# A change to a kernel

A Trainium2 kernel in raw Bass. Each change is traced through the code before it is run; then its result is given, and at the end why.

## The inputs

From the reference program:

~~~python
D_MODEL = 1024
BATCH = 1
SEQ = 128
DEPTH = 2
DEC_BATCH = 1
DEC_SEQ = 256
PAST_LEN = 128
GRID_W = 64
N_MIXERS = 2
N_HYENA_LAYERS = (DEPTH + 1) // 2
N_ATTN_LAYERS = DEPTH // 2
SHORT_CONV = 3
FILTER_HIDDEN = 64
N_BANDS = 16
POS_EMB_DIM = 1 + 2 * N_BANDS
DECAY_TARGET = 1e-2
FAST_DECAY_PCT = 0.3
SLOW_DECAY_PCT = 1.5
N_HEADS = 16
HEAD_DIM = D_MODEL // N_HEADS
WIN_ROWS = 8
WIN_COLS = 16
Q_BLOCK = 128
N_GROUPS = 4
EXPERTS_PER_GROUP = 4
N_EXPERTS = N_GROUPS * EXPERTS_PER_GROUP
TOP_K = 2
D_EXPERT = 512
DEEPNORM_ALPHA = (2 * DEPTH) ** 0.25
DEEPNORM_BETA = (8 * DEPTH) ** -0.25
LN_EPS = 1e-5
kernel_name = 'hybrid_hyena_natten_hmoe_diffusion_step'
~~~

The reference program's inputs, by name, type and shape:

~~~text
x_prompt: float32 [1, 128, 1024]
x_sample: float32 [1, 256, 1024]
cache_k: float32 [1, 1, 16, 128, 64]
cache_v: float32 [1, 1, 16, 128, 64]
c: float32 [1, 1024]
c_ctx: float32 [1024]
w_ada: float32 [2, 1024, 6144]
b_ada: float32 [2, 6144]
ln_g: float32 [2, 2, 1024]
ln_b: float32 [2, 2, 1024]
hy_w_in: float32 [1, 1024, 3072]
hy_b_in: float32 [1, 3072]
hy_conv_w: float32 [1, 3, 3072]
hy_conv_b: float32 [1, 3072]
hy_f_w1: float32 [1, 33, 64]
hy_f_b1: float32 [1, 64]
hy_f_w2: float32 [1, 64, 64]
hy_f_b2: float32 [1, 64]
hy_f_w3: float32 [1, 64, 2048]
hy_f_freq: float32 [1, 64]
hy_decay: float32 [1, 2048]
hy_d: float32 [1, 1024]
hy_w_out: float32 [1, 1024, 1024]
hy_b_out: float32 [1, 1024]
na_w_qkv: float32 [1, 1024, 3072]
na_b_qkv: float32 [1, 3072]
na_rpb: float32 [1, 16, 15, 31]
na_w_out: float32 [1, 1024, 1024]
na_b_out: float32 [1, 1024]
moe_w_group: float32 [2, 1024, 4]
moe_b_group: float32 [2, 4]
moe_w_expert: float32 [2, 1024, 16]
moe_b_expert: float32 [2, 16]
moe_w_up: float32 [2, 16, 1024, 1024]
moe_w_down: float32 [2, 16, 512, 1024]
~~~

## The kernel

This version passes the check below. Parts that the changes do not touch are left out, as marked.

~~~python
import itertools
import math
from contextlib import ExitStack
import numpy as np
import concourse.bass as bass
from concourse import mybir
D = 1024
KT = D // 128
PROMPT, SAMPLE = 128, 256
TOK = PROMPT + SAMPLE
TT = TOK // 128
COND = [0, 1, 1]
DEPTH = 2
HEADS, DH = 16, 64
# ... lines 15 to 19 left out
SLOT_TOK = 32
MAX_NB = TOK // SLOT_TOK
MAX_BLOCKS = 2 * TOK // SLOT_TOK + EXPERTS
FH, FEAT = 64, 33
ALPHA = (2 * DEPTH) ** 0.25
LN_EPS = 1e-5
PAD = TOK + 3
SEQ_AT = [(0, PROMPT, 1), (PROMPT, TOK, PROMPT + 2)]
TILE_AT = [1, PROMPT + 2, PROMPT + 2 + 128]
NEG = -1.0e30
RING = 6
EXTRA = 5
ADA_W, IN_W, OUT_W, QKV_W = 12, 6, 2, 6
MOE_W = 3 * EXPERTS
COND_SEG = [("cond0", 0, 0), ("cond1", 0, 1), ("cond2", 0, 2), ("cond3", 0, 3), ("cond4", 0, 11),
            ("cond5", 1, 0), ("cond6", 1, 1), ("cond7", 1, 2), ("cond8", 1, 3)]
DOTS = [[4, 5, 6, 7, 8, 9, 10], [4, 5, 6, 7, 8, 9, 10, 11]]
# ... lines 37 to 44 stand in the diff
def place_weights():
    free, held, last, loads = list(range(RING)), [], {}, {}
    for name in LOAD_ORDER:
        n = PIECES.get(name, 1)
        W_AT[name] = len(W_SLOT)
        if name.startswith("moe"):
            turn = free + [RING + 1, RING + 2, RING, RING + 3, RING + 4]
            slots = [turn[s % len(turn)] for s in range(MOE_W)]
            free = [s for s in slots[-len(turn):] if s < RING]
        else:
            slots = []
            for _ in range(n):
                slots.append(free.pop(0))
                (held if name.startswith("sb") else free).append(slots[-1])
            if name in LAST_DOTS:
                free.append(held.pop())
        for slot in slots:
            loads[slot] = loads.get(slot, 0) + 1
            W_SLOT.append(slot)
            W_COUNT.append(loads[slot])
            W_PREV.append(last.get(slot))
            last[slot] = len(W_SLOT) - 1
place_weights()
def ending(l):
    return [(f"out{l}_00", 1), (f"out{l}_01", 1), (f"out{l}_10", 1), (f"xf{l}_0", 2), (f"out{l}_11", 1), (f"logit{l}_0", 1), (f"tok{l}_0", 2),
            (f"out{l}_20", 1), (f"xf{l}_1", 2), (f"out{l}_21", 1), (f"logit{l}_1", 1), (f"tok{l}_1", 2),
            (f"gf{l}", 1), (f"xf{l}_2", 2), (f"logit{l}_2", 1), (f"tok{l}_2", 2), (f"rank{l}", 1)]
G_AT = {}
_at = 0
for _name, _n in [("mlp0", 1), ("decay0", 1), ("decay1", 1), ("mlp1", 1), ("decay2", 1), ("decay3", 1),
                  ("cond0", 1), ("filt0", 4), ("cond0_sum", 1), ("cond1", 1), ("filt1", 4), ("cond1_sum", 1),
                  ("cond2", 1), ("filt2", 4), ("cond2_sum", 1), ("cond3", 1), ("cond3_sum", 1), ("xm0", 8),
                  *[p for s in range(IN_W) for p in ((f"in_{s}", 4), *([(f"filtK{q}", 4) for q in range(3)] if s == 0 else []))
                    if s < 5],
# ... lines 79 to 85 stand in the diff
def bank_of(g):
    if g in APART:
        return APART[g]
    shift = 0
    for first, fixed, bank in (("out0_00", "xf0_2", 4), ("xm1_0", "xm1_0", 0), ("out1_00", "xf1_2", 4)):
        if g >= G_AT[first]:
            shift = bank - G_AT[fixed] % 8
    return (g + shift) % 8
V_ADA, V_CC, V_CS, V_BQK = 0, 96, 104, 112
V_BIN, V_CW, V_CB = 128, 152, 224
V_LNG, V_LNB = 248, 280
V_COLS = 312
MLP_W1, MLP_W2, MLP_COL = TOK, TOK + FH, TOK + 3 * FH
MLP_COLS = MLP_COL + 3
DFT_COLS = 2560
MC_TRI, MC_ONES, MC_PREF = 0, 128, 256
# ... lines 102 to 144 left out
def side_by_side(A, feat, cols):
# ... lines 146 to 152 left out
    for half in range(2):
        mlp[0:FH, MLP_W2 + half * FH:MLP_W2 + (half + 1) * FH] = A["hy_f_w2"][0]
# ... lines 155 to 171 left out
def build(nc, A, y_prompt, y_sample, new_k, new_v):
# ... lines 173 to 177 left out
    with ctx:
# ... lines 179 to 181 left out
        RA = RING * 16384
        RX0 = RA + 12288 + 12384
        RTOK = RX0 + 12384
        RK = RTOK + 12288
        RM = RK + 24576
# ... lines 187 to 190 left out
        hT = at("hT", [128, KT, TOK], RA)
# ... lines 192 to 210 left out
        tok = at("tok", [128, TT, D], RTOK)
# ... lines 212 to 237 left out
        bv = at("bv", [128, D], RM + 8192)
# ... lines 239 to 303 left out
        ps = [ctx.enter_context(nc.psum_tensor(f"bank{i}", [128, 512], f32)) for i in range(8)]
# ... lines 305 to 308 left out
        group_ready = sem("group_ready")
        evacuated = [sem(f"evacuated{b}") for b in range(8)]
        first_in, x_in, filt_in, rows_in, rows_moe_in, moe_in, att_in, dft_in = (
            sem(n) for n in ("first_in", "x_in", "filt_in", "rows_in", "rows_moe_in", "moe_in", "att_in", "dft_in"))
# ... lines 313 to 351 left out
        def bank_spans(t):
            if t < 2:
                return [(bank_at(t, o), slice(256 * o, 256 * o + 256)) for o in range(4)]
            return [(ps[6 + h][:, :], slice(512 * h, 512 * h + 512)) for h in range(2)]
        def w_view(i, k, n):
            return ring[W_SLOT[i]][:, :].rearrange("p (k n) -> p k n", k=k)
        def cond_rows(l):
            return ring[W_SLOT[W_AT[f"sb{l}"]]]
        def wait_weights(eng, i):
            eng.wait_ge(w_loaded[W_SLOT[i]], 16 * W_COUNT[i])
        def wait_group(eng, g):
            eng.wait_ge(group_ready, g + 1)
        def wait_evacuated(eng, g):
            eng.wait_ge(evacuated[g % 8], g // 8 + 1)
# ... lines 366 to 369 left out
        def _(sp):
            def last_group(j):
                for seg, _, _ in COND_SEG:
                    if j == W_AT[seg]:
                        return G_AT[seg]
                for l in range(DEPTH):
                    if 0 <= j - W_AT[f"out{l}"] < OUT_W:
                        return G_AT[f"out{l}_2{j - W_AT[f'out{l}']}"]
                for s in range(IN_W):
                    if j == W_AT[f"in_{s}"]:
                        return G_AT[f"in_{s}"] + 3
                for s in range(QKV_W):
                    if j == W_AT[f"qkv_{s}"]:
                        return G_AT["qk"] + 4 * s + 3 if s < 4 else G_AT["v"] + TT * (s - 4) + TT - 1
            def wait_slot_free(i):
# ... lines 385 to 387 left out
                for l in range(DEPTH):
                    m = W_AT[f"moe{l}"]
# ... lines 390 to 392 left out
                    if j == W_AT[f"sb{l}"]:
                        sp.wait_ge(dot_done, len(DOTS[0]) + l * len(DOTS[1]))
                        return
                    for r, n in enumerate(DOTS[l]):
                        if j == W_AT[f"dot{l}_{n}"]:
                            sp.wait_ge(dot_done, l * len(DOTS[0]) + r + 1)
                            return
                sp.wait_ge(group_ready, last_group(j) + 1)
            def load(i, src, k):
                wait_slot_free(i)
                sp.dma_start(w_view(i, k, 4096 // k), src.rearrange("(k p) n -> p k n", p=128)
# ... lines 404 to 411 left out
            def experts(l):
                up, down = A["moe_w_up"][l], A["moe_w_down"][l]
                first = W_AT[f"moe{l}"]
                def piece(i, src):
                    sp.dma_start(w_view(i, 4, 1024), src.rearrange("o (k p) n -> p (o k) n", p=128)
                                 ).then_inc(w_loaded[W_SLOT[i]], 16)
                S = moe_sems[l]
                def wait_used(i):
                    e, c = divmod(i, 3)
# ... lines 421 to 425 left out
                for i in range(MOE_W):
                    e, c = divmod(i, 3)
# ... lines 428 to 431 left out
                    if e < FIRST:
                        who = slice(e, e + 1)
# ... lines 434 to 440 left out
                    elif i == RING or i == RING + 1:
                        sp.wait_ge(group_ready, G_AT[f"out{l}_21"] + 1)
                        if l == 1:
                            sp.wait_ge(kv_out, 32)
                    elif i == RING + 2:
                        sp.wait_ge(group_ready, G_AT[f"tok{l}_2"] + 2)
# ... lines 447 to 459 left out
            def cond(k):
                seg, l, n = COND_SEG[k]
                load(W_AT[seg], A["w_ada"][l][:, n * 512:(n + 1) * 512], 8)
            def load_named(name):
# ... lines 464 to 466 left out
                elif name == "in_0":
                    i = W_AT[name]
                    wait_slot_free(i)
                    for b, landed in enumerate((in0_half, w_loaded[W_SLOT[i]])):
                        sp.dma_start(w_view(i, 8, 512)[:, 4 * b:4 * b + 4, :],
                                     A["hy_w_in"][0][512 * b:512 * b + 512, 0:512].rearrange("(k p) n -> p k n", p=128)).then_inc(landed, 16)
                elif kind == "in":
                    load(W_AT[name], A["hy_w_in"][0][:, int(n) * 512:(int(n) + 1) * 512], 8)
                elif kind == "qkv":
                    load(W_AT[name], A["na_w_qkv"][0][:, int(n) * 512:(int(n) + 1) * 512], 8)
                elif kind.startswith("dot"):
                    l = int(kind[3:])
                    r = 512 * (int(n) - DOTS[l][0])
                    load(W_AT[name], A[f"k_ada{l}"][r:r + 512, :], 4)
                else:
                    i = W_AT[name]
# ... lines 483 to 487 left out
            sp.dma_start(dabs[0:1, :], bass.AP(A["hy_decay"].tensor, A["hy_decay"].offset, [[0, 1], [1, 2 * D]])).then_inc(dabs_in, 16)
            for d in range(2):
                sp.dma_start(fw3[d * FH:(d + 1) * FH, :], A["hy_f_w3"][0][:, d * D:(d + 1) * D]).then_inc(filt_in, 16)
            cond(0)
            cond(1)
            cond(2)
            cond(3)
            sp.dma_start(x[:, 0, :], A["x_prompt"][0]).then_inc(x_in, 16)
            sp.dma_start(x[:, 1:3, :], A["x_sample"][0].rearrange("(t p) d -> p t d", p=128)).then_inc(x_in, 16)
            for name in LOAD_ORDER[LOAD_ORDER.index("in_0"):LOAD_ORDER.index("out0")]:
                load_named(name)
                if name == "in_0":
                    sp.dma_start(dft[:], A["k_dft"]).then_inc(dft_in, 16)
                    sp.wait_ge(group_ready, G_AT["decay3"] + 1)
                    sp.dma_start(skip[:], bass.AP(A["hy_d"].tensor, A["hy_d"].offset, [[0, 128], [1, D]])).then_inc(dft_in, 16)
            for s in range(OUT_W):
# ... lines 504 to 510 stand in the diff
                load(W_AT["out1"] + s, A["na_w_out"][0][:, s * 512:(s + 1) * 512], 8)
            experts(1)
            rows_after_experts(1)
            for h in range(2):
                hs = slice(h * 512, (h + 1) * 512)
                sp.wait_ge(ln_done, 3 * TT + 1 + h)
                sp.dma_start(y_sample[0, 128:256, hs], x[:, 2, hs]).then_inc(y_out, 16)
            for h in range(2):
                hs = slice(h * 512, (h + 1) * 512)
                sp.wait_ge(prompt_done, h + 1)
                sp.dma_start(y_prompt[0, :, hs], x[:, 0, hs]).then_inc(y_out, 16)
            for h in range(2):
                hs = slice(h * 512, (h + 1) * 512)
                sp.wait_ge(ln_done, 3 * TT + 3 + h)
                sp.dma_start(y_sample[0, 0:128, hs], x[:, 1, hs]).then_inc(y_out, 16)
            sp.wait_ge(y_out, 96)
        @block.gpsimd
        def _(pool):
            def row_to_all(dst, src, n):
                return pool.dma_start(dst, bass.AP(src.tensor, src.offset, [[0, 128], [1, n]]))
            for n in range(6):
                t, h = divmod(n, 2)
# ... lines 533 to 539 left out
            for n in range(6):
                h, q = divmod(n, 3)
                hs = slice(h * 512, (h + 1) * 512)
                for r in range(2 if n < 5 else 1):
                    pool.wait_ge(tmp_ready, 2 * n + r + 1)
                    nc.gpsimd.tensor_tensor(Y[:, q, r, hs], Y[:, q, r, hs], ytmp[n % 2][:, r, :], (ALU.subtract, ALU.add)[r]
# ... lines 546 to 551 left out
            def moe_side(l):
# ... lines 553 to 563 left out
                for t in range(TT):
                    for h in range(2):
                        wait_evacuated(pool, G_AT[f"tok{l}_{t}"] + h)
                    pool.dma_start(token_rows[l][512 * t:512 * t + 512, :].rearrange("(p j) n -> p (j n)", j=4), tok[:, t, :]
# ... lines 568 to 595 left out
                load_group(1, slice(1, 2), 1)
                load_group(2, slice(2, 3), 0)
                pool.wait_ge(nb_ready, l + 1)
                pool.wait_ge(evacuated[G_AT[f"gf{l}"] % 8], G_AT[f"gf{l}"] // 8 + 1)
# ... lines 600 to 609 left out
            pool.wait_ge(group_ready, G_AT["inv"] + KT)
# ... lines 611 to 613 left out
            pool.dma_start(kctxT[:], A["cache_kT"].rearrange("(k p) t -> p k t", p=128)).then_inc(att_in, 16)
            pool.dma_start(vctx[:].rearrange("t (h d) -> t h d", d=DH),
                           A["cache_v"][0, 0].rearrange("h t d -> t h d")).then_inc(att_in, 16)
            row_to_all(bv[:], A["na_b_qkv"][:, 2 * D:3 * D], D).then_inc(att_in, 16)
# ... lines 618 to 630 left out
            for h in range(2):
                hs = slice(h * 512, (h + 1) * 512)
                pool.wait_ge(norm_done, 2 * TT * 3 + h + 1)
                nc.gpsimd.tensor_tensor(x[:, 0, hs], x[:, 0, hs], rows_moe[:, 1, hs], ALU.mult).then_inc(prompt_scaled, 1)
                pool.wait_ge(prompt_scaled, h + 1)
                nc.gpsimd.tensor_tensor(x[:, 0, hs], x[:, 0, hs], rows_moe[:, 2, hs], ALU.add).then_inc(prompt_done, 1)
        @block.tensor
        def _(pe):
            def bank(g):
                if g >= 8:
                    wait_evacuated(pe, g - 8)
                return ps[bank_of(g)]
            def mm(out, lhsT, rhs, first=True, last=True):
                return nc.tensor.matmul(out, lhsT, rhs, start=first, stop=last)
            def cond_rows_of(k):
                name, l, n0 = COND_SEG[k]
                i = W_AT[name]
                out = bank(G_AT[name])
                wait_weights(pe, i)
                w = w_view(i, 8, 512)
                for j in range(KT):
                    q = slice(32 * (j % 4), 32 * (j % 4) + 32)
                    last = mm(out[q, :], scond[:, j, :], w[:, j, :], j < 4, j >= 4)
                last.then_inc(group_ready, 1)
            def cond_sum_of(k):
                name, l, n0 = COND_SEG[k]
                out = bank(G_AT[f"{name}_sum"])
                wait_evacuated(pe, G_AT[name])
                for f in range(4):
                    last = mm(out[:, 2 * f:2 * f + 2], arow_at[l][:, n0 % 2, f * 128:(f + 1) * 128], cond_sum[:])
                last.then_inc(group_ready, 1)
            def gates(name, l, first_col, conds=(0, 1)):
                for c in conds:
                    for h in range(2):
                        g = G_AT[name] + 2 * (c - conds[0]) + h
                        out = bank(g)
                        for j in range(4):
                            col = mod[l][:, first_col + 4 * h + j, c:c + 1]
                            last = mm(out[:, j * 128:(j + 1) * 128], col.to_broadcast([128, 128]), ident[:])
                        last.then_inc(group_ready, 1)
            def transpose_tiles(name, src, count):
                for j in range(count):
                    out = bank(G_AT[name] + j)
                    for t in range(TT):
                        last = nc.tensor.transpose(out[:, t * 128:(t + 1) * 128], src[:, t, j * 128:(j + 1) * 128], ident[:])
                    last.then_inc(group_ready, 1)
            def turn_tile(name, src, t):
                for h in range(2):
                    out = bank(G_AT[name] + h)
                    for j in range(4):
                        last = nc.tensor.transpose(out[:, j * 128:(j + 1) * 128], src(4 * h + j, t), ident[:])
                    last.then_inc(group_ready, 1)
            def x_block(j, t):
                return x[:, t, j * 128:(j + 1) * 128]
            def to_tokens(name, src):
                for t in range(TT):
                    for h in range(2):
                        out = bank(G_AT[name] + 2 * t + h)
                        for j in range(4):
                            last = nc.tensor.transpose(out[:, j * 128:(j + 1) * 128], src(4 * h + j, t), ident[:])
                        last.then_inc(group_ready, 1)
            pe.wait_ge(mlp_in, 16)
            mm(bank(G_AT["mlp0"])[0:FH, 0:TOK], fw1, feat).then_inc(group_ready, 1)
            pe.wait_ge(row_ready, 1)
            pe.wait_ge(ones_ready, 1)
            def spread_decay(c):
                mm(bank(G_AT[f"decay{c}"])[:, :], ones[:], dabs[0:1, 512 * c:512 * c + 512]).then_inc(group_ready, 1)
            def filter_taps(t):
                for h in range(2):
                    for d in range(2):
                        f = slice(d * FH, (d + 1) * FH)
                        mm(bank(G_AT[f"filt{t}"] + 2 * h + d)[:, :], mh2[f, t * 128:(t + 1) * 128],
                           fw3[f, h * 512:(h + 1) * 512]).then_inc(group_ready, 1)
# ... lines 704 to 706 left out
            mm(bank(G_AT["mlp1"])[:, 0:TOK], fw2, mh1[:]).then_inc(group_ready, 1)
# ... lines 708 to 725 left out
            def spectrum_into(out, q, h, cos_src, sin_src):
                cs = slice(h * 512, (h + 1) * 512)
                for r, src in enumerate((cos_src, sin_src)):
                    if q == 0:
                        last = mm(out[r][:, :], (Cp, Sp)[r], src[:, 0, cs])
                    else:
                        for k in range(2):
                            last = mm(out[r][:, :], (Cs, Ss)[r][:, k, (q - 1) * 128:q * 128], src[:, 1 + k, cs],
                                      k == 0, k == 1)
                    last.then_inc(group_ready, 1)
            pe.wait_ge(x_in, 32)
            transpose_tiles("xm0", x, KT)
            for s in range(IN_W):
                i = W_AT[f"in_{s}"]
                w = w_view(i, 8, 512)
                if s == 0:
                    pe.wait_ge(in0_half, 16)
                    for k in range(KT):
# ... lines 744 to 746 left out
                        for f in range(4):
                            last = mm(bank(G_AT["in_0"] + f)[:, 0:TOK], w[:, k, f * 128:(f + 1) * 128], hT0[:, k, :], k == 0, k == KT - 1)
                            if k == KT - 1:
                                last.then_inc(group_ready, 1)
                else:
                    wait_weights(pe, i)
                for f in range(4 if s > 0 else 0):
                    out = bank(G_AT[f"in_{s}"] + f)
                    for k in range(KT):
                        last = mm(out[:, 0:TOK], w[:, k, f * 128:(f + 1) * 128], hT0[:, k, :], k == 0, k == KT - 1)
                    last.then_inc(group_ready, 1)
                if s == 0:
                    pe.wait_ge(dft_in, 32)
                    for q in range(3):
                        for h in range(2):
                            out = [bank(G_AT[f"filtK{q}"] + 2 * h + r) for r in range(2)]
# ... lines 763 to 773 left out
            for n in range(6):
                out = [bank(G_AT[f"dft{n}"] + r) for r in range(2)]
                spectrum_into(out, n % 3, n // 3, tok, tok)
            cond_sum_of(6)
            for j in range(KT):
# ... lines 779 to 783 left out
                out = bank(G_AT["inv"] + j)
                js = slice(j * 128, (j + 1) * 128)
                mm(out[:, 0:128], Y[:, 0, 0, js], Cpi, True, False)
                mm(out[:, 0:128], Y[:, 0, 1, js], Spi, False, True)
                n = 0
                for q in range(2):
                    for r in range(2):
                        last = mm(out[:, 128:TOK], Y[:, 1 + q, r, js], (Ci, Si)[r][:, q, :], n == 0, n == 3)
                        n += 1
                last.then_inc(group_ready, 1)
# ... lines 794 to 796 left out
            def project_out(l, src):
                def half(t, h):
                    i = W_AT[f"out{l}"] + h
                    wait_weights(pe, i)
                    w = w_view(i, 8, 512)
                    out = bank(G_AT[f"out{l}_{t}{h}"])
                    for k in range(KT):
                        last = mm(out[:, :], src[:, k, t * 128:(t + 1) * 128], w[:, k, :], k == 0, k == KT - 1)
                    last.then_inc(group_ready, 1)
                def turn(t):
                    for h in range(2):
                        out = bank(G_AT[f"xf{l}_{t}"] + h)
# ... lines 809 to 811 left out
                        last.then_inc(group_ready, 1)
                def logits(t):
                    out = bank(G_AT[f"logit{l}_{t}"])
                    for h in range(2):
                        wait_evacuated(pe, G_AT[f"xf{l}_{t}"] + h)
                        for k in range(4 * h, 4 * h + 4):
                            last = mm(out[:, 0:20], hT[:, k, t * 128:(t + 1) * 128], wr[:, k, :], k == 0, k == KT - 1)
                    last.then_inc(group_ready, 1)
                def rows_of(t):
                    turn_tile(f"tok{l}_{t}", lambda j, t: hT[:, j, t * 128:(t + 1) * 128], t)
                half(0, 0)
                half(0, 1)
                half(1, 0)
                turn(0)
                half(1, 1)
# ... lines 827 to 829 left out
                half(2, 0)
                turn(1)
                half(2, 1)
                logits(1)
                rows_of(1)
                out = bank(G_AT[f"gf{l}"])
                pe.wait_ge(mod_ready, (3, 5)[l])
                for c in range(2):
                    for h in range(2):
                        for o in range(4):
                            col = mod[l][:, 40 + 2 * o + h, c:c + 1]
                            last = mm(out[32 * o:32 * o + 32, 256 * c + 128 * h:256 * c + 128 * h + 128],
                                      col.to_broadcast([128, 32]), ident[:])
                last.then_inc(group_ready, 1)
# ... lines 844 to 846 left out
            def moe(l):
                S = moe_sems[l]
                def add_x(strips):
                    for o in strips:
                        mm(ps[2 + o][:, :].rearrange("p (t n) -> p t n", t=2), eye_alpha[:], x[:, 0:2, 256 * o:256 * o + 256], True, False)
                wait_evacuated(pe, G_AT[f"tok{l}_1"] + 1)
# ... lines 853 to 859 left out
                out = bank(G_AT[f"rank{l}"])
                tri, ones = mc[:, MC_TRI:MC_TRI + 128], mc[:, MC_ONES:MC_ONES + 128]
                mm(out[:, 0:64], tri, Msel[:].rearrange("p t e -> p (t e)"), True, False)
                for u in range(TT):
                    last = mm(out[:, 16 * u + 16:64].rearrange("p (t e) -> p t e", e=16), ones,
                              Msel[:, u:u + 1, :].to_broadcast([128, TT - u, 16]), False, u == TT - 1)
                last.then_inc(group_ready, 1)
                wait_evacuated(pe, G_AT[f"logit{l}_2"])
                for h in range(2):
                    wait_evacuated(pe, G_AT[f"tok{l}_2"] + h)
                pe.wait_ge(wk_ready, l + 1)
                for k in range(2):
                    for t in range(TT):
                        last = mm(ps[6 + k][:, t * 128:(t + 1) * 128], wk[:, k, t:t + 1].to_broadcast([128, 128]), ident[:])
                last.then_inc(spread_ready, 1)
                wait_all_evacuated(pe, G_AT[f"rank{l}"] + 1)
                first = W_AT[f"moe{l}"]
                def combine(done, end=False):
                    for r in range(TT):
                        if r == 2:
                            pe.wait_ge(S["combined"], done)
                        for o in range(4):
                            t = ((2, 0, 1), (0, 1, 2))[o % 2][r]
                            last = mm(bank_at(t, o), ohT[32 * o:32 * o + 32, t, :], yg[32 * o:32 * o + 32, COND[t], :], False,
# ... lines 884 to 889 left out
                def expert(e, nb, base):
# ... lines 891 to 894 left out
                    wup = [w_view(i0 + c, 4, 1024) for c in range(2)]
                    wd = w_view(i0 + 2, 4, 1024)
                    groups = (0, nb) if e < EXPERTS - 1 else (0, whole_pairs(base + nb) - base)
                    with pe.Fori(*groups) as b:
                        w1 = base + b + 1
                        pe.wait_ge(S["xgT_ready"], w1)
                        for k in range(KT):
# ... lines 902 to 904 left out
                            for q in range(4):
                                last = mm(ps[0][32 * q:32 * q + 32, 0:256].rearrange("s (g n) -> s g n", n=32),
# ... lines 907 to 914 left out
                        for q in range(4):
                            for o in range(4):
                                last = mm(ps[1][32 * o:32 * o + 32, 0:256], heT[:, 32 * q:32 * q + 32],
                                          wd[:, q, 256 * o:256 * o + 256], q == 0, q == 3)
                        last.then_inc(S["y_ready"], 1)
                    mm(ps[0][0:2, 0:2], ident[:, 0:2], ident[:, 0:2]).then_inc(expert_done[l], 1)
                    return nb_next
                pe.wait_ge(S["oh_ready"], 1)
                for t in range(TT):
                    for j in range(4):
                        last = mm(ps[1][32 * j:32 * j + 32, 0:256], hot[:, t, :], tok[:, t, 256 * j:256 * j + 256], t == 0, t == TT - 1)
# ... lines 926 to 929 left out
                for k in range(2):
                    for t in range(TT):
                        last = mm(ps[6 + k][:, t * 128:(t + 1) * 128], idxf[:, k, t:t + 1].to_broadcast([128, 128]), ident[:])
# ... lines 933 to 937 left out
                for n in range(2 * TT):
                    for j in range(4):
                        last = mm(ps[1][32 * j:32 * j + 32, 256:256 + LIST], oh2[:, n // TT, n % TT, :], in_group[:, n, :],
# ... lines 941 to 944 left out
                for h in range(2):
                    last = mm(ps[6 + h][:, :], eye_alpha[:], x[:, 2, 512 * h:512 * h + 512], True, False)
# ... lines 947 to 953 left out
                    nb, total = nb_next, nb + total
                total = whole_pairs(total)
                pe.wait_ge(S["ohT_ready"], total + 1)
                pe.wait_ge(S["yg_ready"], total * 2 + 2)
                combine(total * 2 + 1, True).then_inc(acc_ready, 1)
            project_out(0, yT)
            moe(0)
            cond_rows_of(7)
            cond_rows_of(8)
            cond_sum_of(7)
            cond_sum_of(8)
            for k in (7, 8):
                wait_evacuated(pe, G_AT[f"cond{k}_sum"])
            pe.wait_ge(norm_done, 2 * TT + 2)
            turn_tile("xm1_0", x_block, 0)
            pe.wait_ge(norm_done, 2 * TT + 4)
# ... lines 970 to 978 stand in the diff
                w = w_view(i, 8, 512)
                for f in range(4):
                    out = bank(G_AT["qk"] + 4 * s + f)
                    for k in range(KT):
# ... lines 983 to 999 stand in the diff
            gates("gm1a", 1, 16, (0,))
            gates("gm1b", 1, 16, (1,))
            wait_all_evacuated(pe, G_AT["out1_00"])
            pe.wait_ge(att_in, 48)
            units = TT * PAIRS
            def scores(u):
                t, j = divmod(u, PAIRS)
                if u >= 2:
                    pe.wait_ge(p_ready if u - 2 < PAIRS else max_ready, 2 * (u - 1))
                S = [ps[2 * (u % 2) + i] for i in range(2)]
                d = [slice(DH * i, DH * i + DH) for i in range(2)]
                q = [qT[d[i], j, t * 128:(t + 1) * 128] for i in range(2)]
                if t == 0:
                    for i in range(2):
                        last = mm(S[i][:, 0:PROMPT], q[i], kT[d[i], j, 0:PROMPT])
                else:
                    for i in range(2):
                        mm(S[i][:, 0:SAMPLE], q[i], kT[d[i], j, PROMPT:TOK])
                    for i in range(2):
                        last = mm(S[i][:, SAMPLE:SAMPLE + PAST], q[i], kctxT[d[i], j, :])
                last.then_inc(s_ready, 1)
            def flip(u):
# ... lines 1022 to 1026 left out
                for i in range(2):
                    for c in range(1 if u < PAIRS else 3):
                        cs = slice(c * 128, (c + 1) * 128)
                        last = nc.tensor.transpose(ps[4 + i][:, cs], P[:, u % 3, i, cs], ident[:])
                last.then_inc(t_ready, 1)
            def weigh(u):
                t, j = divmod(u, PAIRS)
# ... lines 1034 to 1038 left out
                values = [tok[:, 0, :]] if t == 0 else [tok[:, 1, :], tok[:, 2, :], vctx[:, :]]
                for c, val in enumerate(values):
                    for i in range(2):
                        hs = slice((2 * j + i) * DH, (2 * j + i + 1) * DH)
                        last = mm(ps[6 + quad % 2][DH * i:DH * i + DH, (u % 4) * 128:(u % 4 + 1) * 128], val[:, hs],
# ... lines 1044 to 1056 left out
        def _(act):
# ... lines 1058 to 1061 left out
            def cond_rows_copied(k):
# ... lines 1063 to 1065 left out
                nc.scalar.activation(arow_at[l][:, n0 % 2, :], ps[bank_of(g)][:, :], ACT.Copy).then_inc(evacuated[g % 8], 1)
            def cond_sum_copied(k):
# ... lines 1068 to 1070 left out
                nc.scalar.activation(mod[l][:, 4 * n0:4 * n0 + 4, :].rearrange("p f c -> p (f c)"), ps[bank_of(g)][:, 0:8],
                                     ACT.Copy).then_inc(evacuated[g % 8], 1)
# ... lines 1073 to 1091 left out
            def condition_rows(l):
                wait_weights(act, W_AT[f"sb{l}"])
                both = cond_rows(l)[:, 0:2 * D]
                nc.scalar.activation(both, both, ACT.Silu).then_inc(sb_ready, 1)
            def spectrum_sin(q):
                for h in range(2):
                    g = G_AT[f"filtK{q}"] + 2 * h + 1
                    wait_group(act, g)
                    nc.scalar.activation(K[:, q, 1, h * 512:(h + 1) * 512], ps[bank_of(g)][:, :], ACT.Copy).then_inc(evacuated[g % 8], 1)
            def modulate_odd(name, l, shift, scale, dst=hT):
                for j in range(1, KT, 2):
                    g = G_AT[name] + j
                    wait_group(act, g)
                    for c, (a, b) in enumerate(((0, PROMPT), (PROMPT, TOK))):
                        last = nc.scalar.activation(dst[:, j, a:b], ps[bank_of(g)][:, a:b], ACT.Identity,
                                                    bias=mod[l][:, shift + j, c:c + 1], scale=mod[l][:, scale + j, c:c + 1])
                    last.then_inc(evacuated[g % 8], 1)
# ... lines 1109 to 1122 left out
            for n in range(24):
# ... lines 1124 to 1127 left out
                for a, b, at_ in SEQ_AT:
                    last = nc.scalar.activation(zt[:, n % 2, at_:at_ + b - a], ps[bank_of(g)][:, a:b], ACT.Identity,
                                                bias=VT[:, V_BIN + n:V_BIN + n + 1])
                last.then_inc(evacuated[g % 8], 1)
# ... lines 1132 to 1144 left out
            for n in range(6):
                g = G_AT["ut"] + n
                wait_group(act, g)
                nc.scalar.activation(tok[:, n // 2, (n % 2) * 512:(n % 2 + 1) * 512], ps[bank_of(g)][:, :], ACT.Copy
                                     ).then_inc(evacuated[g % 8], 1)
# ... lines 1150 to 1158 left out
            def center_tile(n, t):
                act.wait_ge(mean_ready, TT * n + t + 1)
                spans = [(x[:, t, hs], hs) for hs in (slice(0, 512), slice(512, 1024))] if n % 2 == 0 else bank_spans(t)
# ... lines 1162 to 1165 left out
            def modulate_upper(name, l, shift, scale, t):
# ... lines 1167 to 1169 left out
                for j in range(4):
                    last = nc.scalar.activation(hT[:, 4 + j, t * 128:(t + 1) * 128], ps[bank_of(g)][:, j * 128:(j + 1) * 128], ACT.Identity,
                                                bias=mod[l][:, shift + 4 + j, c:c + 1], scale=mod[l][:, scale + 4 + j, c:c + 1])
                last.then_inc(evacuated[g % 8], 1)
            def rows_of(l, t):
                for h in range(2):
                    g = G_AT[f"tok{l}_{t}"] + h
                    wait_group(act, g)
                    nc.scalar.activation(tok[:, t, :].rearrange("a (j m p) -> a m j p", j=4, m=KT)[:, 4 * h:4 * h + 4, :, :],
                                         ps[bank_of(g)][:, :].rearrange("a (m j p) -> a m j p", m=4, j=4), ACT.Copy
                                         ).then_inc(evacuated[g % 8], 1)
            def moe(l):
# ... lines 1182 to 1191 left out
                nc.scalar.activation(gate_s[:].rearrange("p c n -> p (c n)"), ps[bank_of(g)][:, :], ACT.Copy).then_inc(evacuated[g % 8], 1)
# ... lines 1193 to 1236 left out
                if l == 0:
                    act.wait_ge(mod_ready, 4)
                    modulate_upper("xm1_1", 1, 0, 8, 1)
                    modulate_upper("xm1_2", 1, 0, 8, 2)
# ... lines 1241 to 1247 left out
            for j in range(KT):
                g = G_AT["qk"] + KT + j
                wait_group(act, g)
                nc.scalar.activation(kT[:, j, :], ps[bank_of(g)][:, 0:TOK], ACT.Identity,
                                     bias=VT[:, V_BQK + KT + j:V_BQK + KT + j + 1]).then_inc(evacuated[g % 8], 1)
            for g in (G_AT["v"], G_AT["v"] + TT):
                wait_evacuated(act, g)
            act.dma_start(new_v[0, 0].rearrange("h t d -> t h d"), tok[:, 0, :].rearrange("t (h d) -> t h d", d=DH)
                          ).then_inc(kv_out, 16)
            for h in range(2):
                g = G_AT["kctx"] + h
                wait_group(act, g)
                nc.scalar.activation(kst[:, h * 512:(h + 1) * 512], ps[bank_of(g)][:, :], ACT.Copy).then_inc(evacuated[g % 8], 1)
            for h in range(2):
                wait_evacuated(act, G_AT["kctx"] + h)
# ... lines 1263 to 1265 left out
            def exponentials(u):
                for i in range(2):
                    m = slice(2 * u + i, 2 * u + i + 1)
# ... lines 1269 to 1293 left out
        def _(dve):
# ... lines 1295 to 1321 left out
            def dot_row(l, r):
                p, q = divmod(r, 4)
                n = DOTS[l][p]
                i = W_AT[f"dot{l}_{n}"]
# ... lines 1326 to 1330 left out
                for c in range(2):
                    ins = v.tensor_tensor_reduce(scratch, w_view(i, 4, D)[:, q, :], cond_rows(l)[:, c * D:(c + 1) * D], 1.0, 0.0,
# ... lines 1333 to 1347 left out
            for n in range(2):
                g = G_AT[f"mlp{n}"]
                wait_group(dve, g)
                p = slice(0, FH * (n + 1))
                arg, rnd = marg[p, :], mrnd[p, :]
                v.tensor_scalar(arg, ps[bank_of(g)][p, 0:TOK], fcol[p, n:n + 1], fcol[p, 2:3], ALU.add, ALU.mult
                                ).then_inc(evacuated[g % 8], 1)
# ... lines 1355 to 1360 left out
                for c in (2 * n, 2 * n + 1):
                    g = G_AT[f"decay{c}"]
                    wait_group(dve, g)
                    v.tensor_copy(dabs[:, 512 * c:512 * c + 512], ps[bank_of(g)][:, :]).then_inc(evacuated[g % 8], 1)
            for t in range(TT):
                dve.wait_ge(decay_ready, t + 1)
                for h in range(2):
                    n = 2 * t + h
                    hs = slice(h * 512, (h + 1) * 512)
# ... lines 1370 to 1372 left out
                    for d in range(2):
                        wait_group(dve, g + d)
                        v.tensor_tensor(ftmp[n % 2][:, d, :], ps[bank_of(g + d)][:, :],
                                        decay[:, t, d * D + h * 512:d * D + (h + 1) * 512], ALU.mult
                                        ).then_inc(evacuated[(g + d) % 8], 1)
# ... lines 1378 to 1380 left out
                    link(v.scalar_tensor_tensor(out=hsum[:, t, hs], in0=ftmp[n % 2][:, 1, :], scalar=cols[:, 3 + t:4 + t],
# ... lines 1382 to 1384 left out
            def spectrum_cos(q):
                dve.wait_ge(dft_in, 32)
                for h in range(2):
                    g = G_AT[f"filtK{q}"] + 2 * h
                    hs = slice(h * 512, (h + 1) * 512)
                    wait_group(dve, g)
                    v.tensor_tensor(K[:, q, 0, hs], ps[bank_of(g)][:, :], skip[:, hs], ALU.add).then_inc(evacuated[g % 8], 1)
            cond_done(0, 0, 16, G_AT["cond3_sum"] + 1)
            v.memset(credit[:, 3:4], 0.0).then_inc(mod_ready, 1)
            def gates(name):
                for n in range(4):
                    g = G_AT[name] + n
                    wait_group(dve, g)
                    v.tensor_copy(gate[:, n // 2, (n % 2) * 512:(n % 2 + 1) * 512], ps[bank_of(g)][:, :]).then_inc(evacuated[g % 8], 1)
            def modulate_even(name, l, shift, scale, dst=hT):
                for j in range(0, KT, 2):
                    g = G_AT[name] + j
                    wait_group(dve, g)
                    for c, (a, b) in enumerate(((0, PROMPT), (PROMPT, TOK))):
                        last = v.tensor_scalar(dst[:, j, a:b], ps[bank_of(g)][:, a:b], mod[l][:, scale + j, c:c + 1],
                                               mod[l][:, shift + j, c:c + 1], ALU.mult, ALU.add)
                    last.then_inc(evacuated[g % 8], 1)
# ... lines 1407 to 1410 left out
            for n in range(24):
                g = G_AT[f"in_{n // 4}"] + n % 4
                part, j = divmod(n, KT)
# ... lines 1414 to 1432 left out
            for n in range(6):
                h, q = divmod(n, 3)
                hs = slice(h * 512, (h + 1) * 512)
# ... lines 1436 to 1441 left out
                link(v.tensor_tensor(Y[:, q, 0, hs], uc[:, :], K[:, q, 0, hs], ALU.mult))
                v.tensor_tensor(ytmp[n % 2][:, 0, :], us[:, :], K[:, q, 1, hs], ALU.mult).then_inc(tmp_ready, 1)
                v.tensor_tensor(Y[:, q, 1, hs], uc[:, :], K[:, q, 1, hs], ALU.mult).then_inc(evacuated[gc % 8], 1)
                dve.wait_ge(evacuated[gc % 8], gc // 8 + 1)
                v.tensor_tensor(ytmp[n % 2][:, 1, :], us[:, :], K[:, q, 0, hs], ALU.mult).then_inc(evacuated[(gc + 1) % 8], 1)
                wait_evacuated(dve, gc + 1)
                v.memset(credit[:, 5:6], 0.0).then_inc(tmp_ready, 1)
                if n == 5:
                    v.tensor_tensor(Y[:, q, 1, hs], Y[:, q, 1, hs], ytmp[n % 2][:, 1, :], ALU.add).then_inc(Y_ready, 1)
# ... lines 1451 to 1453 left out
            for j in range(KT):
                g = G_AT["inv"] + j
                wait_group(dve, g)
                for a, b, at_ in SEQ_AT:
                    last = v.tensor_tensor(yT[:, j, a:b], ps[bank_of(g)][:, a:b], x0T[:, j, at_:at_ + b - a], ALU.mult)
                last.then_inc(evacuated[g % 8], 1)
# ... lines 1460 to 1477 left out
            def modulate_lower(name, l, shift, scale, t, half=0):
                g = G_AT[name] + half
                wait_group(dve, g)
                c = COND[t]
                for j in range(4):
                    f = 4 * half + j
                    last = v.tensor_scalar(hT[:, f, t * 128:(t + 1) * 128], ps[bank_of(g)][:, j * 128:(j + 1) * 128],
                                           mod[l][:, scale + f, c:c + 1], mod[l][:, shift + f, c:c + 1], ALU.mult, ALU.add)
                last.then_inc(evacuated[g % 8], 1)
            def add_logits(l, t):
# ... lines 1488 to 1490 left out
                ins = v.tensor_tensor(Lg[:, t, :], ps[bank_of(g)][:, 0:20], br[:], ALU.add)
                ins.then_inc(evacuated[g % 8], 1)
                dve.wait_ge(evacuated[g % 8], g // 8 + 1)
            def residual(l):
# ... lines 1495 to 1497 left out
                for name, n in (("gm0", 4),) if l == 0 else (("gm1a", 2), ("gm1b", 2)):
# ... lines 1499 to 1505 left out
                def add_projection(t):
                    for h in range(OUT_W):
                        g = G_AT[f"out{l}_{t}{h}"]
                        hs = slice(h * 512, (h + 1) * 512)
                        wait_group(dve, g)
                        v.tensor_tensor(tmp[:, h, :], ps[bank_of(g)][:, :], gate[:, COND[t], hs], ALU.mult).then_inc(evacuated[g % 8], 1)
                        wait_evacuated(dve, g)
                        link(v.tensor_tensor(x[:, t, hs], x[:, t, hs], tmp[:, h, :], ALU.add))
                        link(v.bn_stats(st[:, t, h, :], x[:, t, hs]))
                    spread_of(2 * l, t, 2)
                    center(2 * l, t)
                for t in range(TT):
# ... lines 1518 to 1520 left out
                    modulate_lower(f"xf{l}_{t}", l, 24, 32, t)
# ... lines 1522 to 1534 left out
            def moe(l):
# ... lines 1536 to 1567 left out
                rk, cnt = ps[bank_of(g)][:, 0:48].rearrange("p (t e) -> p t e", t=TT), ps[bank_of(g)][:, 48:64]
# ... lines 1569 to 1574 left out
                v.scalar_tensor_tensor(out=pos[:], in0=nbase[:, 16:32].unsqueeze(1).to_broadcast([128, TT, 16]),
                                       scalar=float(SLOT_TOK), in1=rk, op0=ALU.mult, op1=ALU.add).then_inc(evacuated[g % 8], 1)
# ... lines 1577 to 1664 left out
                    v.tensor_tensor(yg[:, c, :], ysb[:], gate_s[:, c, :], ALU.mult).then_inc(S["yg_ready"], 1)
                dve.wait_ge(acc_ready, l + 1)
                for t in range(TT):
                    spans = bank_spans(t)
                    for i, (src, _) in enumerate(spans):
                        link(v.bn_stats(st[:, t, i, :], src))
                    spread_of(2 * l + 1, t, len(spans))
                    if t == 1:
                        center(2 * l + 1, 0)
                        center(2 * l + 1, 1)
                if l == 0:
                    cond_done(1, 0, 16, G_AT["cond8_sum"] + 1)
                    v.memset(credit[:, 4:5], 0.0).then_inc(mod_ready, 1)
                    center(2 * l + 1, 2)
            residual(0)
            moe(0)
# ... lines 1681 to 1692 stand in the diff
                v.tensor_scalar(qT[:, j, :], ps[bank_of(g)][:, 0:TOK], VT[:, V_BQK + j:V_BQK + j + 1], DH ** -0.5,
                                ALU.add, ALU.mult).then_inc(evacuated[g % 8], 1)
                for r in (2 * j, 2 * j + 1):
                    dot_row(1, r)
            for r in range(2 * KT, DOT_ROWS[1]):
# ... lines 1698 to 1710 stand in the diff
                    wait_group(dve, g)
                    v.tensor_copy(gate[:, c, h * 512:(h + 1) * 512], ps[bank_of(g)][:, :]).then_inc(evacuated[g % 8], 1)
            units = TT * PAIRS
            def maximum(u):
                dve.wait_ge(s_ready, u + 1)
                for i in range(2):
                    S, m = ps[2 * (u % 2) + i], nmax[:, 2 * u + i:2 * u + i + 1]
                    if u < PAIRS:
                        ins = v.reduce_max(m, S[:, 0:PROMPT], AX, negate=True)
                    else:
                        if i == 0:
                            dve.wait_ge(t_ready, u - 2)
                            dve.wait_ge(bias_in[(u - PAIRS) % 3], 16 * ((u - PAIRS) // 3 + 1))
                            dve.wait_ge(pad_ready, 1)
                        ins = v.tensor_tensor_reduce(P[:, u % 3, i, :], S[:, 0:384], bm[:, (u - PAIRS) % 3, i, :], -1.0, 3.0e38,
                                                     ALU.add, ALU.min, m)
# ... lines 1727 to 1739 left out
            def heads_out(w):
                t, half = divmod(w, 2)
                dve.wait_ge(pv_done, 4 * w + 4)
                v.tensor_copy(qT[:, 4 * half:4 * half + 4, t * 128:(t + 1) * 128],
# ... lines 1744 to 1757 left out
            for src, hs in bank_spans(2):
                link(v.scalar_tensor_tensor(out=x[:, 2, hs], in0=src, scalar=mv[:, 2, 0:1], in1=rows_moe[:, 1, hs],
# ... lines 1760 to 1762 left out
            for h in range(2):
                hs = slice(h * 512, (h + 1) * 512)
                v.scalar_tensor_tensor(out=x[:, 2, hs], in0=x[:, 2, hs], scalar=sd[:, 0, 2:3], in1=rows_moe[:, 2, hs],
                                       op0=ALU.mult, op1=ALU.add).then_inc(ln_done, 1)
            for h in range(2):
                hs = slice(h * 512, (h + 1) * 512)
                dve.wait_ge(norm_done, 2 * TT * 3 + 2 + h + 1)
                link(v.tensor_tensor(x[:, 1, hs], x[:, 1, hs], rows_moe[:, 1, hs], ALU.mult))
                v.tensor_tensor(x[:, 1, hs], x[:, 1, hs], rows_moe[:, 2, hs], ALU.add).then_inc(ln_done, 1)
# ... lines 1772 to 1796 left out
~~~

## The check

Each version is built for the chip and then run in the instruction-level simulator with its race detector on. The run must end, and the outputs must be finite and agree with the reference within bounds. A version can fail by a data race, a semaphore race, a deadlock, NaN or inf, wrong values, a read of memory that it has not written, or a refusal by the build. The simulator fills memory that was never written with NaN and refuses most reads of bytes that still belong to an earlier tile.

## Change 1, to the kernel above

~~~diff
--- before.py
+++ after.py
@@ -37,8 +37,8 @@
 DOT_ROWS = [4 * len(pieces) for pieces in DOTS]
 LOAD_ORDER = ["cond0", "cond1", "cond2", "cond3", "in_0", "sb0", "dot0_4", "in_1", "dot0_5", "dot0_6", "in_2", "dot0_7", "in_3", "dot0_8",
               "in_4", "dot0_9", "cond4", "in_5", "dot0_10", "cond5", "cond6", "out0", "moe0", "cond7", "cond8",
-              "sb1", "qkv_0", "dot1_4", "dot1_5", "qkv_1", "dot1_6", "dot1_7", "qkv_2", "dot1_8", "dot1_9", "qkv_3", "dot1_10", "dot1_11",
-              "qkv_4", "qkv_5", "out1", "moe1"]
+              "qkv_4", "qkv_5", "sb1", "qkv_0", "dot1_4", "dot1_5", "qkv_1", "dot1_6", "dot1_7", "qkv_2", "dot1_8", "dot1_9", "qkv_3",
+              "dot1_10", "dot1_11", "out1", "moe1"]
 LAST_DOTS = [f"dot{l}_{DOTS[l][-1]}" for l in range(DEPTH)]
 PIECES = {"out0": OUT_W, "out1": OUT_W, "moe0": MOE_W, "moe1": MOE_W}
 W_AT, W_SLOT, W_COUNT, W_PREV = {}, [], [], []
@@ -79,7 +79,7 @@
                   ("cond4", 1), ("in_5", 4), ("cond4_sum", 1), ("cond5", 1),
                   ("ut", 6), ("cond5_sum", 1), ("cond6", 1), *[(f"dft{n}", 2) for n in range(6)], ("cond6_sum", 1),
                   ("inv", 8), ("gm0", 4), *ending(0),
-                  ("cond7", 1), ("cond8", 1), ("cond7_sum", 1), ("cond8_sum", 1), ("xm1_0", 2), ("xm1_1", 2), ("xm1_2", 2), ("qk", 16), ("v", 6), ("kctx", 2), ("gm1a", 2), ("gm1b", 2), *ending(1)]:
+                  ("cond7", 1), ("cond8", 1), ("cond7_sum", 1), ("cond8_sum", 1), ("xm1_0", 2), ("xm1_1", 2), ("xm1_2", 2), ("v", 6), ("qk", 16), ("kctx", 2), ("gm1a", 2), ("gm1b", 2), *ending(1)]:
     G_AT[_name] = _at
     _at += _n
 APART = {G_AT[f"cond{k}{part}"]: k - 7 for k in (7, 8) for part in ("", "_sum")}
@@ -504,7 +504,7 @@
                 load(W_AT["out0"] + s, A["hy_w_out"][0][:, s * 512:(s + 1) * 512], 8)
             experts(0)
             for name in LOAD_ORDER[LOAD_ORDER.index("cond7"):LOAD_ORDER.index("out1")]:
-                if name == "qkv_1":
+                if name == "dot1_4":
                     rows_after_experts(0)
                 load_named(name)
             for s in range(OUT_W):
@@ -970,9 +970,17 @@
             turn_tile("xm1_1", x_block, 1)
             pe.wait_ge(norm_done, 2 * TT + 6)
             turn_tile("xm1_2", x_block, 2)
-            for t in range(TT):
-                for h in range(2):
-                    wait_evacuated(pe, G_AT[f"xm1_{t}"] + h)
+            for h in range(2):
+                i = W_AT[f"qkv_{4 + h}"]
+                wait_weights(pe, i)
+                w = w_view(i, 8, 512)
+                for t in range(TT):
+                    for half in range(2):
+                        wait_evacuated(pe, G_AT[f"xm1_{t}"] + half)
+                    out = bank(G_AT["v"] + TT * h + t)
+                    for k in range(KT):
+                        last = mm(out[:, :], hT[:, k, t * 128:(t + 1) * 128], w[:, k, :], k == 0, k == KT - 1)
+                    last.then_inc(group_ready, 1)
             for s in range(4):
                 i = W_AT[f"qkv_{s}"]
                 wait_weights(pe, i)
@@ -983,17 +991,9 @@
                         last = mm(out[:, 0:TOK], w[:, k, f * 128:(f + 1) * 128], hT[:, k, :], k == 0, k == KT - 1)
                     last.then_inc(group_ready, 1)
             for h in range(2):
-                i = W_AT[f"qkv_{4 + h}"]
-                wait_weights(pe, i)
-                w = w_view(i, 8, 512)
-                for t in range(TT):
-                    out = bank(G_AT["v"] + TT * h + t)
-                    for k in range(KT):
-                        last = mm(out[:, :], hT[:, k, t * 128:(t + 1) * 128], w[:, k, :], k == 0, k == KT - 1)
-                    last.then_inc(group_ready, 1)
-            for h in range(2):
                 out = bank(G_AT["kctx"] + h)
                 for j in range(4):
+                    wait_evacuated(pe, G_AT["qk"] + KT + 4 * h + j)
                     last = nc.tensor.transpose(out[:, j * 128:(j + 1) * 128], kT[:, 4 * h + j, 0:128], ident[:])
                 last.then_inc(group_ready, 1)
             pe.wait_ge(mod_ready, 5)
@@ -1681,12 +1681,20 @@
             modulate_lower("xm1_0", 1, 0, 8, 0)
             modulate_lower("xm1_0", 1, 0, 8, 0, 1)
             modulate_lower("xm1_1", 1, 0, 8, 1)
-            modulate_lower("xm1_2", 1, 0, 8, 2)
             dve.wait_ge(rows_moe_in, 32)
             for t in range(TT):
+                if t == 1:
+                    modulate_lower("xm1_2", 1, 0, 8, 2)
                 wait_group(dve, G_AT[f"xm1_{t}"] + 1)
                 affine_g(t, rows_moe)
                 affine_b(t, rows_moe[:, 2, :])
+            dve.wait_ge(att_in, 48)
+            for n in range(6):
+                g = G_AT["v"] + n
+                h, t = divmod(n, TT)
+                hs = slice(h * 512, (h + 1) * 512)
+                wait_group(dve, g)
+                v.tensor_tensor(tok[:, t, hs], ps[bank_of(g)][:, :], bv[:, hs], ALU.add).then_inc(evacuated[g % 8], 1)
             for j in range(KT):
                 g = G_AT["qk"] + j
                 wait_group(dve, g)
@@ -1698,13 +1706,6 @@
                 dot_row(1, r)
             cond_done(1, 16, 48, None)
             v.memset(credit[:, 4:5], 0.0).then_inc(mod_ready, 1)
-            dve.wait_ge(att_in, 48)
-            for n in range(6):
-                g = G_AT["v"] + n
-                h, t = divmod(n, TT)
-                hs = slice(h * 512, (h + 1) * 512)
-                wait_group(dve, g)
-                v.tensor_tensor(tok[:, t, hs], ps[bank_of(g)][:, :], bv[:, hs], ALU.add).then_inc(evacuated[g % 8], 1)
             for c, name in enumerate(("gm1a", "gm1b")):
                 for h in range(2):
                     g = G_AT[name] + h
~~~

### Trace

1. Hunks in order.
- `LOAD_ORDER`: `qkv_4`, `qkv_5` move ahead of `sb1`. This alters `W_AT`, `W_SLOT`, `W_COUNT` and `W_PREV`.
- `G_AT`: `("v", 6)` moves ahead of `("qk", 16)`. Group numbers and banks change; the total does not.
- SP: `rows_after_experts(0)` is called before `dot1_4` instead of before `qkv_1`.
- PE: the v projection moves ahead of qk, with per-tile waits on `xm1_t`. The all-tile wait before qk goes.
- PE: the old v block goes, and `kctx` gains `wait_evacuated(pe, G_AT["qk"] + KT + 4 * h + j)`.
- DVE: `modulate_lower("xm1_2", ...)` moves behind tile 0's affine; the v evacuation (`tok`, `bv`, `att_in`) moves ahead of the qk loop.

2. Slots. Before `moe0` all six ring slots are free, since `LAST_DOTS` returns `sb0`'s slot; call them f0..f5. `turn` has 11 entries. With 48 pieces, the last 11 are turn[4..10], then turn[0..3], so free = f4, f5, f0, f1, f2, f3.
- cond7 f4, cond8 f5, qkv_4 f0, qkv_5 f1, sb1 f2 (held), qkv_0 f3.
- dot1_4 f4, dot1_5 f5, qkv_1 f0, dot1_6 f1, dot1_7 f3, qkv_2 f4.
- dot1_8 f5, dot1_9 f0, qkv_3 f1, dot1_10 f3, dot1_11 f4, then f2 is returned.
- out1 takes f5 and f0. Free is then f1, f3, f4, f2, f5, f0, still six for `moe1`.

Counts and predecessors are derived from these lists, so no constant goes stale.

3. Can SP's in-order queue deadlock? Each wait follows from `W_PREV`:
- qkv_1 waits for qkv_4's last group, v+2; `last_group` gives `G_AT["v"] + TT * (s - 4) + TT - 1`, and the v loop has h outside t, so v+2 is right.
- dot1_6 waits for v+5. dot1_7 waits for qk+3.
- qkv_2 waits for dot1_4 done (rows 0 to 3, DVE trips j=0,1), which needs qk+0 and qk+1 from qkv_0 and `sb1`, all loaded earlier.
- dot1_8 waits for dot1_5 (j=2,3), still qkv_0. dot1_9 waits for qk+7, from qkv_1.
- qkv_3 waits for dot1_6 (rows 8 to 11, j=4,5), from qkv_1. dot1_10 waits for dot1_7 (j=6,7).
- dot1_11 waits for qk+11, from qkv_2.

Every wait needs only loads earlier in the queue. On PE, qk+8..11 need DVE's evacuation of qk+0..3, and qk+12..15 that of qk+4..7; DVE reaches j=7 with rows 14 and 15 from dot1_7, already issued. No cycle.

4. Does the rows transfer enter a cycle? DVE now does `dve.wait_ge(rows_moe_in, 32)` before modulating `xm1_2`, and PE's v t=2 needs that modulation. SP reaches `rows_after_experts(0)` after cond7, cond8, qkv_4, qkv_5, sb1, qkv_0, whose slots were last held by `moe0` pieces. None waits on v or qk. The body of `rows_after_experts` is left out; nothing printed ties it to `xm1_2`'s evacuation.

5. Banks. From `xm1_0` the shift makes its bank 0, so xm1 holds 0 to 5, v holds 6, 7, 0, 1, 2, 3, and qk starts at 4. kctx follows the 22 groups of v and qk together, as before, so gm1a, gm1b and `out1_00` keep their numbers.
- Do v+0 and v+1 overwrite `moe(0)` accumulators in banks 6 and 7? `bank_spans(2)` has tile 2 there. `pe.wait_ge(norm_done, 2 * TT + 6)` stands before `turn_tile("xm1_2", ...)`, so tile 2's centred reads are finished.
- v+2 to v+5 wait for xm1+0 to xm1+3; qk+0 and qk+1 wait for xm1+4 and xm1+5; qk+2 waits for v+0. These match the physical banks. The Trainium skill warns that two engines in one bank and quadrant at once collide; the g-8 wait keeps PE away until the reader has finished.

6. Group numbering. `group_ready` counts completions, so PE must issue in `G_AT` order: v, qk, kctx, gm1a, gm1b. It does. The skill's TensorE page states that matmuls complete in program order, so the count identifies the group. `evacuated[b]` may be raised by ACT or DVE, but group g is issued only after g-8 is evacuated, so increments in one residue stay ordered.

7. `hT`. v at tile t reads all eight k blocks of columns t. The two waits on `xm1_t` cover the low half from DVE and the upper half (DVE for tile 0, ACT for tiles 1 and 2). qk reads all tokens, and by the end of h=0 every tile has been waited for, so the removed wait is subsumed.

8. `kT` and kctx. The old ordering came from v's bank waits on qk+8 onward. Does that disappear? Now h=0 waits qk+8..11 and h=1 waits qk+12..15, exactly the blocks `kT[:, 4 * h + j, 0:128]`. ACT writes block j under group qk+KT+j. Closed by the added line.

9. `tok`. v overwrites `tok[:, t, hs]` earlier than before. The `moe(0)` readers precede DVE's `dve.wait_ge(acc_ready, l + 1)`, and PE raises that after the final combine. Expert weights in the extra ring slots were consumed before it too. ACT's `new_v` transfer still waits for v and v+TT, tile 0's two halves, and those expressions follow `G_AT`.
`scores` and `weigh` come after `wait_all_evacuated(pe, G_AT["out1_00"])`. Whether `dot_row`'s `scratch` overlaps `tok` is in left-out lines; nothing printed shows that it does.

10. `bv`. DVE keeps `dve.wait_ge(att_in, 48)` before reading it, and three transfers of 16 give 48. Pool's visible condition is `group_ready >= inv + KT`, long past; lines 611 to 613 are left out. PE reaches qk+2 only after v+0 is evacuated, so a Pool wait on a late qk event would be a cycle, but none is printed.

11. DVE affine on x. For t=0 it rewrites `x[:, 0]` after `wait_group(dve, G_AT["xm1_0"] + 1)`, so PE's transposes have read it. Tile 1's affine follows `xm1_1`'s groups, and `xm1_2`'s modulation does not touch `x`. The group for `xm1_2` needs no DVE work behind that point, so no wait loops back.

12. Weighing. No certain fault appears. The riskiest new access is kctx's transpose of `kT` without v in between, closed by the added `wait_evacuated` on qk+KT+4h+j. Next is the SP queue with its new slots, closed by step 3. What remains is the unseen aliasing of `scratch` and Pool's unseen waits. The forecast is that the version passes.

Verdict before the run: it passes the check (chance of passing: 80 in 100).

### Result

The version passed the check.

## Why change 1 passed

A near version failed with a data race:

~~~text
RaceCondition: Single-core race (core 0)
READ(kT_70) without proper synchronization with prior op WRITE(kT_70) which is Activation instruction #243, but this READ is only synchronized with Activation instructions through #242.
Prior Instruction I-7766 : ACT Activation wait:S[group_ready]>=155 out=[dt.float32@kT_70_set+384:[[3072, 128], [1, 384]]] in=[dt.float32@bank5_set:[[512, 128], [1, 384]], dt.float32@first_157_set+121:[[448, 128], [1, 1]], 1, 0] func=ActivationFunctionType.Identity  update:S[evacuated2]++1
[cut]
~~~

From that version to this one:

~~~diff
--- before.py
+++ after.py
@@ -994,4 +994,5 @@
                 out = bank(G_AT["kctx"] + h)
                 for j in range(4):
+                    wait_evacuated(pe, G_AT["qk"] + KT + 4 * h + j)
                     last = nc.tensor.transpose(out[:, j * 128:(j + 1) * 128], kT[:, 4 * h + j, 0:128], ident[:])
                 last.then_inc(group_ready, 1)
~~~

The place most likely to break was `kctx`, whose transposes on PE read `kT` blocks that ACT writes. With v moved ahead, v is 139 to 144, qk 145 to 160, `kctx` 161 and 162. `bank(g)` waits only for g-8: group 161 for 153 (`kT` block 0), group 162 for 154 (block 1). So in the first pass blocks 1 to 3 have no wait.

The near version's message names that write: `wait:S[group_ready]>=155` is group 154, offset 384 is block 1, and the read is synchronized through ACT #242, one short of #243. The only differing line, `wait_evacuated(pe, G_AT["qk"] + KT + 4 * h + j)`, makes each transpose wait for its own block. Unguarded reads of the later blocks are likely too; the message does not reach them.

In the kernel before the change, v stood between qk and `kctx`. v's bank waits reached 147 to 152 (blocks 0 to 5), `kctx`'s own reached 153 and 154 (blocks 6 and 7), so every block was covered in time by bank reuse alone.

The rule, from the code and the message: a bank wait orders a read of SBUF if the evacuation it names wrote those bytes, or came later on the engine that wrote them, and an earlier evacuation on that engine does not show the write complete; the message counts the read as synchronized with every ACT instruction through #242.

The trace in hindsight. The forecast was right. Step 8 decided it: the added wait names qk+8 to qk+11 for the first pass and qk+12 to qk+15 for the second, exactly the blocks read. Step 8's account of the old order is short: v's waits reached qk+13, and `kctx`'s own bank waits gave qk+14 and qk+15. Step 4 (the body of `rows_after_experts`), step 9 (`scratch` against `tok`) and step 10 (Pool's lines) rested on left-out code; the pass settles those doubts for the simulator, though a chip run was not run.

To carry over. When a block of matmul groups is moved from between a producer and a consumer of an SBUF tensor, list which producer groups the consumer's bank-reuse waits now name, and check that each block read is covered by a wait on its own write or on a later one of the same engine.
